# A change to a kernel

A Trainium2 kernel in raw Bass. Each change is traced through the code before it is run; then its result is given, and at the end why.

## The inputs

From the reference program:

~~~python
D_MODEL = 1024
BATCH = 1
SEQ = 512
DEPTH = 2
HEAD_DIM_ATTN = 64
N_HEADS_SB = 8
N_HEADS_DIL = 8
WIDTH_SB = N_HEADS_SB * HEAD_DIM_ATTN
WIDTH_DIL = N_HEADS_DIL * HEAD_DIM_ATTN
ATTN_WIDTH = WIDTH_SB + WIDTH_DIL
DIL_CONFIGS = ((128, 1), (512, 4), (2048, 16))
Q_BLOCK = 128
NUM_BUCKETS = 32
MAX_DISTANCE = 2048
N_HEADS_MLSTM = 8
HEAD_DIM_MLSTM = D_MODEL // N_HEADS_MLSTM
MLSTM_WIDTH = N_HEADS_MLSTM * HEAD_DIM_MLSTM
MLSTM_CHUNK = 128
CONV_WIDTH = 4
FORGET_BIAS_LO = 3.0
FORGET_BIAS_HI = 6.0
D_FF = 2816
N_EVEN = (DEPTH + 1) // 2
N_ODD = DEPTH // 2
EPS = 1e-6
RMS_EPS = 1e-6
LN_EPS = 1e-5
MIX_WIDTH = D_MODEL
POOL_WIDTH = MIX_WIDTH // 2
POOL_WINDOWS = (2, 4, 8, 16)
POOL_GROUPS = len(POOL_WINDOWS)
POOL_GROUP_DIM = POOL_WIDTH // POOL_GROUPS
SSM_WIDTH = MIX_WIDTH - POOL_WIDTH
SSM_GROUP_DIM = 16
SSM_GROUPS = SSM_WIDTH // SSM_GROUP_DIM
SSM_STATE = 64
DT_MIN = 0.001
DT_MAX = 0.1
CONV_CHANNELS = D_MODEL
CONV_KERNEL = 31
N_EVEN_2 = (DEPTH + 1) // 2
def setup_inputs(seed=0):
    out = dict(first_inputs(seed))
    for name, value in second_inputs(seed + 1).items():
        if name != "x":
            out[name + "_2"] = value
    return out
def setup_inputs(seed=0):
    import zlib
    import numpy as np
    out = dict(_drawn_inputs(seed))
    spreads = {}
    factors = {'mlstm_head_g': 21.919,
     'even_norm_2': 3.741,
     'pool_scale_2': 7.115,
     'ssm_log_dt_2': 41.688,
     'ssm_a_re_2': 64.0,
     'ssm_a_im_2': 37.752,
     'ssm_b_re_2': 55.376,
     'ssm_b_im_2': 50.432,
     'ssm_c_re_2': 54.648,
     'ssm_c_im_2': 51.72,
     'odd_norm_2': 4.361,
     'conv_b_2': 22.722,
     'conv_ln_g_2': 18.569,
     'conv_ln_b_2': 51.012}
    for name, (base, spread) in spreads.items():
        noise = np.random.default_rng([zlib.crc32(name.encode()), seed]).standard_normal(out[name].shape)
        drawn = base * np.exp(spread * noise) if base else spread * noise
        out[name] = jnp.asarray(drawn.astype(out[name].dtype))
    for name, factor in factors.items():
        out[name] = (out[name] * factor).astype(out[name].dtype)
    return out
~~~

## The kernel

This version passes the check below. Parts that the changes do not touch are left out, as marked.

~~~python
from contextlib import ExitStack
import numpy as np
import concourse.bass as bass
from concourse import mybir
F32 = mybir.dt.float32
F32R = mybir.dt.float32r
ALU = mybir.AluOpType
ACT = mybir.ActivationFunctionType
AX = mybir.AxisListType
P = 128
T = 512
D = 1024
KD = D // P
FF = 2816
KF = FF // P
DN = (8, 8, 6)
NB_BUCKETS = 32
RING = 4
SLOT = KD * P
AHEAD = RING - 1
HEADS = 8
EPS_RMS = 1e-6
EPS_LN = 1e-5
CONV_K = 31
PAD = CONV_K - 1
POOL_TAPS = 7
MCONV_K = 4
NSTATE_T = 16
STEP = 4
CH = 2 * 16
NCH = T // STEP
TWO_PI = 6.2831845
ROUND = 12582912.0
NEG = -1e30
STRIP_W = 5 * P
OFF = (0, 512, 896, 1152)
PACKED = 1280
SECTIONS = []
for _name, _kinds in (("ffn0", "f"), ("attn", "a"), ("ffn1", "f"), ("ffn2", "f"), ("mlstm", "m"),
                      ("ffn3", "f"), ("even", "e"), ("odd", "o")):
    SECTIONS += {
        "f": [(_name + ".gu", 2 * KF), (_name + ".dn", len(DN) * KD)],
        "a": [("attn.qk", 16), ("attn.v", 8), ("attn.out", 8)],
        "m": [("mlstm.qk", 16), ("mlstm.v", 8), ("mlstm.o", 8), ("mlstm.out", 8)],
        "e": [("even.in", 16), ("even.glu", 4), ("even.out", 8)],
        "o": [("odd.in", 24), ("odd.out", 8)],
    }[_kinds]
BLK, TILE = {}, {}
_b = _t = 0
for _name, _n in SECTIONS:
    BLK[_name], TILE[_name] = _b, _t
    _b += _n
    _t += KD if _name.endswith(("dn", "glu")) else _n
NBLK = dict(SECTIONS)
BLOCKS = _b
SPLIT = {}
_c = 0
for _name, _n in (("ffn0", 8), ("attn", 8), ("ffn1", 8), ("ffn2", 8), ("mlstm", 8), ("ffn3", 8), ("even", 8),
                  ("glu", 4), ("even.y", 8), ("odd", 8), ("odd.y", 8), ("final", 8)):
    SPLIT[_name] = _c
    _c += _n
TNO = {}
_c = 0
for _name, _n in SPLIT.items():
    TNO[_name] = _c
    _c += 0 if _name.startswith("ffn") else 4 if _name == "glu" else 8
POSTS = ["ffn0", "attn", "ffn1", "ffn2", "mlstm", "ffn3"]
FOLLOWS = {"ffn0": "attn", "attn": "ffn1", "ffn1": "ffn2", "ffn2": "mlstm", "mlstm": "ffn3", "ffn3": "even"}
EVENT = {"ffn0.pre": 0, "odd.pre": 2 * len(POSTS) + 1, "final": 2 * len(POSTS) + 2}
for _i, _name in enumerate(POSTS):
    EVENT[_name + ".post"] = 2 * _i + 1
    EVENT[FOLLOWS[_name] + ".pre"] = 2 * _i + 2
ADDED = {"ffn0.pre": 0, "odd.pre": 7 + 18 * len(POSTS), "final": 13 + 18 * len(POSTS)}
for _i, _name in enumerate(POSTS):
    ADDED[_name] = 7 + 18 * _i
VEC = {}
_c = 0
for _name, _n in (("norm_g", 96), ("even_norm", 8), ("odd_norm", 8), ("final_norm", 8), ("pool_scale", 4),
                  ("ssm_d", 4), ("conv_b", 8), ("ln_g", 8), ("ln_b", 8), ("head_g", 8), ("conv_w", 31 * 8),
                  ("mconv_w", 4 * 16), ("log_dt", 16), ("a_re", 16), ("a_im", 16), ("b_i", 1), ("b_f", 1)):
    VEC[_name] = _c
    _c += _n
NVEC = _c
GCOL = {"ffn0.pre": 0, "ffn0.post": 8, "attn.pre": 16, "attn.post": 24, "ffn1.pre": 32, "ffn1.post": 40,
        "ffn2.pre": 48, "ffn2.post": 56, "mlstm.pre": 64, "mlstm.post": 72, "ffn3.pre": 80, "ffn3.post": 88,
        "even.pre": VEC["even_norm"], "odd.pre": VEC["odd_norm"], "final": VEC["final_norm"]}
C_ID, C_TRI, C_ONE, C_INV = 0, P, 2 * P, 3 * P
NCONST = C_INV + 64
def skewed(scratch):
    w = HEADS * STRIP_W
    return bass.AP(tensor=scratch.tensor, offset=scratch.offset + w + P - 1,
                   ap=[[w - 1, P], [STRIP_W, HEADS], [1, T]])
def build(nc, x_in, weights, vecs, consts, rel_bias, buckets, w_gates, pool_w, bst, cst, scratch, turn, out):
    ctx = ExitStack()
    with ctx:
        def sem(name):
            return ctx.enter_context(nc.semaphore(name))
        def chunks(ap, n=None):
            return ap.rearrange("p (a n) -> p a n", n=n or T)
        def at(buf, i):
            return buf[:, bass.ds(i, 1), :].rearrange("p a n -> p (a n)")
        base = (nc.sbuf_base + 31) // 32 * 32
        X, XH, XL, HF, MIX = 0, 4096, 8192, 12288, 16384
        RAW = MIX + 24576
        WH = RAW + RING * SLOT
        REST = WH + RING * SLOT
        def place(name, col, cols, dtype=F32):
            return nc.alloc_sbuf_tensor_at(name + "_sb", [P, cols], dtype, offset=base + 4 * col)
        x = chunks(place("x", X, 4096)[:, :])
        xh = chunks(place("xh", XH, 4096, F32R)[:, :])
        xl = chunks(place("xl", XL, 4096, F32R)[:, :])
        xs = place("xs", XH, 8192)
        xh_f = xh.bitcast(F32)
        sq = chunks(xs[:, 0:4096])
        hf_f = place("hf", HF, 4096)
        hf = chunks(hf_f[:, :])
        mix = place("mix", MIX, 24576)
        hh = chunks(place("hh", MIX, KF * T, F32R)[:, :])
        hl = chunks(place("hl", MIX + KF * T, KF * T, F32R)[:, :])
        raw = chunks(place("raw", RAW, RING * SLOT)[:, :], SLOT)
        wh = chunks(place("wh", WH, RING * SLOT, F32R)[:, :], SLOT)
        wl = chunks(place("wl", RAW, RING * SLOT, F32R)[:, :], SLOT)
        wh_f, hh_f = wh.bitcast(F32), hh.bitcast(F32)
        rest = [REST]
        def sb(name, cols):
            rest[0] += cols
            return place(name, rest[0] - cols, cols)
        cst_sb = sb("consts", NCONST)
        vec = sb("vecs", (NVEC + 7) // 8 * 8)[:, 0:NVEC]
        rstd = sb("rstd", T)
        std = sb("std", T)
        acc = sb("acc", T)
        small = sb("small", 320)
        wg = sb("wg", KD * 2 * HEADS)
        pw = sb("pw", T)
        gain = sb("gain", 17 * NSTATE_T)
        def region0(start, n):
            return mix[:, start:start + n]
        sg = hf[:, 0:2, :]
        ht = hf[:, 2:4, :]
        ident = cst_sb[:, C_ID:C_ID + P]
        negtri = cst_sb[:, C_TRI:C_TRI + P]
        ones = cst_sb[:, C_ONE:C_ONE + P]
        negones = sb("negones", P)
        eps = sb("eps", 8)
        inv_d = sb("inv_d", 8)[:, 0:1]
        cols = sb("cols", 32)
        spare_cols = sb("spare_cols", 40)
        spare_next = [0]
        def unused():
            spare_next[0] += 1
            return spare_cols[:, spare_next[0] - 1:spare_next[0]]
        x_sq, root, rate_post, rate_pre, both = (cols[:, 4 * j:4 * j + 4] for j in range(5))
        diag_post, diag_pre = std, acc
        gauge = chunks(xs[:, :])
        gauge_mix = chunks(region0(0, 16 * T))
        gauge0 = chunks(region0(0, 8 * T))
        def region(start, n):
            return mix[:, start:start + n]
        qkT = chunks(region(0, 16 * T))
        va = chunks(region(8192, 4 * T))
        vd = chunks(region(10240, 4 * T))
        strip = chunks(region(12288, HEADS * T))
        mqk = chunks(region(0, 16 * T))
        mv = region(8192, 4 * D).rearrange("p (a n) -> p a n", n=D)
        sigo = chunks(region(12288, KD * T))
        uin = chunks(region(0, 8 * T))
        zin = chunks(region(4096, 8 * T))
        cos_f, sin_f, dec_f = (region(8192 + NSTATE_T * NCH * j, NSTATE_T * NCH) for j in range(3))
        ut_f = region(14336, NSTATE_T * NCH)
        lag_f = [region(16384 + 2048 * q, 2048) for q in range(2)]
        toep_f = region(20480, 2048)
        y_hi = chunks(place("y_hi", MIX + 10240, 4 * T, F32R)[:, :])
        y_lo = chunks(place("y_lo", MIX + 12288, 4 * T, F32R)[:, :])
        y_hi_f = y_hi.bitcast(F32)
        gpad = region(0, KD * (T + PAD)).rearrange("p (a n) -> p a n", n=T + PAD)
        cc = chunks(region(4608, KD * T))
        zz = chunks(region(8704, KD * T))
        banks = ctx.enter_context(nc.psum_tensor("banks", [P, 8, T], F32))
        lin = [banks[:, i, :] for i in range(4)]
        ps_n = banks[:, 7, :]
        w_loaded = [sem(f"w_loaded{i}") for i in range(RING)]
        x_loaded = [sem(f"x_loaded{i}") for i in range(KD)]
        cols_summed = sem("cols_summed")
        root_ready = sem("root_ready")
        diag_ready = sem("diag_ready")
        spread = sem("spread")
        line_out = sem("line_out")
        gates_loaded = sem("gates_loaded")
        h_mul = sem("h_mul")
        x_squared = sem("x_squared")
        fresh_ready = sem("fresh_ready")
        blocks_done = sem("blocks_done")
        tiles_freed = sem("tiles_freed")
        gate_act = sem("gate_act")
        in_loaded = sem("in_loaded")
        consts_loaded = sem("consts_loaded")
        squares = sem("squares")
        sumsq_ready = sem("sumsq_ready")
        acc_ready = sem("acc_ready")
        branch_sq = sem("branch_sq")
        gate_scaled = sem("gate_scaled")
        g_mul = sem("g_mul")
        tap_prod = sem("tap_prod")
        tap_sum = sem("tap_sum")
        std_ready = sem("std_ready")
        rstd_ready = sem("rstd_ready")
        xn_ready = sem("xn_ready")
        scaled = sem("scaled")
        x_ready = sem("x_ready")
        prep = sem("prep")
        prep_act = sem("prep_act")
        prep_pe = sem("prep_pe")
        strip_line = sem("strip_line")
        strip_out = sem("strip_out")
        strip_in = sem("strip_in")
        out_done = sem("out_done")
        pool_turn = sem("pool_turn")
        tab = sem("tab")
        tab_sin = sem("tab_sin")
        decay_set = sem("decay_set")
        gain_chain = sem("gain_chain")
        lag_b = sem("lag_b")
        b_kept = sem("b_kept")
        b_turned = sem("b_turned")
        b_taken = sem("b_taken")
        u_out = sem("u_out")
        u_in = sem("u_in")
        s_in = sem("s_in")
        s_step = sem("s_step")
        s_state = sem("s_state")
        lag_c = sem("lag_c")
        k_made = sem("k_made")
        k_taken = sem("k_taken")
        k_moved = sem("k_moved")
        y_made = sem("y_made")
        y_taken = sem("y_taken")
        y_out = sem("y_out")
        y_in = sem("y_in")
        w_hi = sem("w_hi")
        w_split = sem("w_split")
        t_ready = sem("t_ready")
        hi_ready = sem("hi_ready")
        h_hi = sem("h_hi")
        h_lo = sem("h_lo")
        a_oh = sem("a_oh")
        m_hh = sem("m_hh")
        m_out = sem("m_out")
        a_abs = sem("a_abs")
        a_ex = sem("a_ex")
        a_exp = sem("a_exp")
        a_ln = sem("a_ln")
        a_mx = sem("a_mx")
        a_odl = sem("a_odl")
        a_oev = sem("a_oev")
        a_oev2 = sem("a_oev2")
        a_osb = sem("a_osb")
        a_p = sem("a_p")
        a_rc = sem("a_rc")
        a_rl = sem("a_rl")
# ... lines 261 to 316 left out
        def g_of(name, c):
            col = GCOL[name] + c
            return vec[:, col:col + 1]
# ... lines 320 to 332 left out
        def first_high(act, b):
            act.wait_ge(w_loaded[b], 16)
            act.activation(wh[:, b, :], raw[:, b, :], ACT.Copy).then_inc(w_hi, 1)
        def first_low(eng, b):
            eng.wait_ge(w_hi, b + 1)
            eng.tensor_tensor(wl[:, b, :], raw[:, b, :], wh_f[:, b, :], ALU.subtract).then_inc(w_split, 1)
# ... lines 339 to 358 left out
        NMX, LSUM, RL = 288, 296, 304
        def col(c, n=16):
            return small[:, c:c + n]
# ... lines 362 to 365 left out
        LB = NB_BUCKETS + 1
# ... lines 367 to 400 left out
        def link(dve, ins):
            chain[0] += 1
            ins.then_inc(prep, 1)
            dve.wait_ge(prep, chain[0])
        def prep_vector(dve):
# ... lines 406 to 408 left out
            dve.memset(eps[:, 1:2], EPS_LN)
            dve.memset(negones[:, :], -1.0).then_inc(tiles_freed, FREE0)
            dve.memset(unused(), 0.0).then_inc(h_lo, 2)
            dve.memset(unused(), 0.0).then_inc(h_mul, 2)
# ... lines 413 to 421 left out
        def halve_vector(dve):
            for c in (8, 40, 56, 88):
                dve.tensor_scalar(vec[:, c:c + 8], vec[:, c:c + 8], 0.5, None, ALU.mult).then_inc(halved, 1)
# ... lines 425 to 480 left out
        def zcols(kb):
            return (banks[:, 0, :], banks[:, 1, 0:384], banks[:, 2, 0:256], banks[:, 2, 256:384])[kb]
        def packed(buf, kb):
            return buf[:, OFF[kb]:OFF[kb] + T - P * kb]
        def two(buf):
            return buf[:, 0:T], buf[:, T:PACKED].rearrange("p (a n) -> p a n", a=2)
# ... lines 487 to 512 left out
        def attention_tensor(pe):
            with pe.Fori(0, 4) as i:
                for e in range(2):
                    rows = slice(64 * e, 64 * e + 64)
                    u = 2 * i + e
                    def scores(qb):
                        pe.wait_ge(a_sadd, 4 * u + qb + 1)
                        pe.matmul(banks[:, 3 + qb % 2, 0:P * (qb + 1)], qdp[rows, P * qb:P * (qb + 1)],
                                  kdp[rows, 0:P * (qb + 1)], start=True, stop=True).then_inc(a_s, 1)
                    def turn(qb):
                        pe.wait_ge(a_p, 4 * u + qb + 1)
                        pe.wait_ge(a_tc, 4 * u + qb + 1)
                        for kb in range(qb + 1):
                            last = pe.transpose(banks[:, 5, P * kb:P * (kb + 1)],
                                                ssb[qb % 2][:, P * kb:P * (kb + 1)], ident)
                        last.then_inc(a_t, 1)
                    if e == 0:
                        pe.wait_ge(a_staged, i + 1)
                    pe.wait_ge(a_w, u + 1)
                    for kb in range(4):
                        last = pe.matmul(zcols(kb), kp[rows, P * kb:P * (kb + 1)], qp[rows, P * kb:T],
                                         start=(kb != 3), stop=False, skip_group_check=True)
                    last.then_inc(a_z, 1)
                    scores(0)
                    scores(1)
                    pe.wait_ge(a_sp, u + 1)
                    for kb in range(4):
                        dst = zcols(kb)
                        last = pe.matmul(dst, negtri, packed(sp_[e], kb), start=False, stop=(kb == 3),
                                         skip_group_check=True)
                        for later in range(kb + 1, 4):
                            last = pe.matmul(dst[:, P * (later - kb):T - P * kb], negones[:, :],
                                             packed(sp_[e], later), start=False, stop=True,
                                             skip_group_check=True)
                    last.then_inc(a_rc, 1)
                    turn(0)
                    scores(2)
                    turn(1)
                    scores(3)
                    turn(2)
                    pe.wait_ge(a_wm, u + 1)
                    pe.wait_ge(a_vst, i + 1)
                    if e == 0:
                        pe.wait_ge(a_oev, i + 1)
                    for kb in range(4):
                        last = pe.matmul(banks[rows, 6, P * kb:T], vp[:, P * kb + 64 * e:P * kb + 64 * e + 64],
                                         packed(wk[e], kb), start=(kb == 0), stop=(kb == 3),
                                         skip_group_check=True)
                    last.then_inc(a_osb, 1)
                    turn(3)
                    pe.wait_ge(a_tc, 4 * u + 5)
                    if e == 0:
                        pe.wait_ge(a_oev2, i + 1)
                    for kb in range(4):
                        last = pe.matmul(banks[rows, 7, P * kb:T], vdp[:, P * kb + 64 * e:P * kb + 64 * e + 64],
                                         packed(pT[e], kb), start=(kb == 0), stop=(kb == 3),
                                         skip_group_check=True)
                    last.then_inc(a_odl, 1)
            pe.wait_ge(a_oev, 5)
            pe.wait_ge(a_oev2, 5)
# ... lines 573 to 778 left out
            def link(ins):
                chain[0] += 1
                ins.then_inc(g_chain, 1)
                dve.wait_ge(g_chain, chain[0])
# ... lines 783 to 843 left out
        def mlstm_pool(pool):
# ... lines 845 to 848 left out
            with pool.Fori(0, 4) as i:
                for e in range(2):
                    u = 2 * i + e
                    pool.wait_ge(m_hid, u + 1)
                    pool.tensor_copy(ms_sel[e], ident[0:HEADS, bass.ds(u, 1)].to_broadcast([HEADS, P]))
                    pool.tensor_copy(ms_c[e].unsqueeze(2), ccols[:, :, bass.ds(u, 1)])
                    pool.tensor_copy(ms_g[e], vec[:, bass.ds(u + VEC["head_g"], 1)]).then_inc(m_staged, 1)
                for e in range(2):
# ... lines 857 to 878 left out
        GAIN_B, GAIN_C, DECAY = (0, 4 * NSTATE_T), (8 * NSTATE_T, 12 * NSTATE_T), 16 * NSTATE_T
        def by_tile(buf, n=NCH):
            return buf.rearrange("p (t n) -> p t n", n=n)
        def by_lag(buf):
            return buf.rearrange("p (t k c) -> p t k c", t=NSTATE_T, k=STEP)
        def tile_of(buf, n):
            return buf[:, NCH * n:NCH * (n + 1)]
# ... lines 886 to 888 left out
            def link(ins):
                made[0] += 1
                ins.then_inc(gain_chain, 1)
                dve.wait_ge(gain_chain, made[0])
            def lag_gain(at_, k):
                return gain[:, at_:at_ + STEP * NSTATE_T].rearrange("p (t k) -> p t k", k=STEP)[:, :, k]
# ... lines 895 to 914 left out
        def lagged_vector(dve, signal, dst, gains, src, tmp, second, n=0):
            def g(which):
                a = gains[which]
                return (gain[:, a:a + STEP * NSTATE_T].rearrange("p (t k) -> p t k", k=STEP).unsqueeze(3)
                        .to_broadcast([P, NSTATE_T, STEP, CH]))
            def v(which):
                return (src[which].rearrange("p (t c) -> p t c", c=CH).unsqueeze(2)
                        .to_broadcast([P, NSTATE_T, STEP, CH]))
            tt = dve.tensor_tensor
            tt(by_lag(dst[0]), g(0), v(0), ALU.mult).then_inc(signal, 1)
# ... lines 925 to 932 left out
        def tables_vector(dve):
            ts, tt = dve.tensor_scalar, dve.tensor_tensor
            dve.wait_ge(iota_ready, 1)
            shape = [P, NSTATE_T, NCH]
            tt(by_tile(sin_f), iota_t.unsqueeze(1).to_broadcast(shape), col(PHI).unsqueeze(2).to_broadcast(shape),
               ALU.mult).then_inc(tab, 1)
            dve.wait_ge(tab, 1)
# ... lines 940 to 946 left out
        def tables_scalar(act):
            act.wait_ge(tab, 5)
            act.activation(sin_f, sin_f, ACT.Sin, scale=TWO_PI)
            act.activation(cos_f, cos_f, ACT.Sin, scale=TWO_PI).then_inc(tab_sin, 1)
        def even_in_tensor(pe, first_three):
            name = "even.in"
            def dense(m):
                pe.wait_ge(w_split, BLK[name] + m + 1)
                if m >= 4:
                    pe.wait_ge(tiles_freed, FREE0 + TILE[name] + m - 3)
                block_mm(pe, lin[m % 4], m % 4, xh, xl)
# ... lines 958 to 1026 left out
        def even_tensor(pe):
            for g in range(4):
                pe.wait_ge(e_pool, g + 1)
                pe.wait_ge(y_taken, 4)
                if g >= 2:
                    pe.wait_ge(t_ready, TNO["even.y"] + g - 1)
                pe.matmul(banks[:, 4 + g % 2, :], pw[:, P * g:P * (g + 1)], r_pool[g], start=True,
                          stop=True).then_inc(e_pm, 1)
            pe.wait_ge(xn_ready, SPLIT["glu"] + 4)
            pe.wait_ge(tiles_freed, FREE0 + TILE["even.glu"])
            for b in range(4):
                pe.wait_ge(w_split, BLK["even.glu"] + b + 1)
                if b >= 2:
                    pe.wait_ge(tiles_freed, FREE0 + TILE["even.glu"] + 2 * b - 2)
                for vg in range(2):
                    for k in range(4):
                        last = product3(pe, lin[2 * (b % 2) + vg], b, 4 * vg + k, y_hi[:, k, :], y_lo[:, k, :],
                                        k == 0, k == 3)
                last.then_inc(blocks_done, 1)
# ... lines 1046 to 1197 left out
        def even_load(pool):
            for dst, src in ((b_raw[0], bst[0]), (b_raw[1], bst[1]), (c_raw[0], cst[0]), (c_raw[1], cst[1])):
                pool.dma_start(dst, src).then_inc(e_loaded, 16)
            pool.iota(iota_t, [[STEP, NCH]], base=0, channel_multiplier=0,
                      allow_small_or_imprecise_dtypes=True).then_inc(iota_ready, 1)
        def even_pool(pool):
            for s in range(1, 4):
                low_part(pool, "even.in", s)
            pool.memset(toep_f, 0.0)
            pool.tensor_copy(by_tile(dec_f), gain[:, DECAY:DECAY + NSTATE_T].unsqueeze(2)
                             .to_broadcast([P, NSTATE_T, NCH])).then_inc(decay_set, 1)
            pool.wait_ge(decay_set, 1)
            pool.memset(by_tile(dec_f)[:, :, 0:1], 0.0).then_inc(decay_set, 1)
# ... lines 1211 to 1231 left out
                act.dma_start(by_tile(y_back)[CH * j:CH * (j + 1), :, :],
                              turn[1, :, NCH * j:NCH * (j + 1)].rearrange("(bl c) n -> c bl n", c=CH)
                              ).then_inc(y_in, 16)
        sig_o = chunks(region(12800, KD * T))
        mean = region(16896, T)
        tap_acc = sig_o
        taps = [region(17408 + T * j, T) for j in range(POOL_TAPS)]
        def odd_tensor(pe):
            for c in range(KD):
                pe.wait_ge(o_conv, c + 3)
                last = pe.matmul(banks[:, 6, :], ones, cc[:, c, :], start=(c == 0), stop=(c == KD - 1))
            last.then_inc(o_sum, 1)
            sumsq_of(pe, squares, 0)
        def odd_scalar(act):
            act.wait_ge(o_v, 1)
            def gate_and_taps(i):
                for s in range(2):
                    if s or not isinstance(i, int):
                        high_part(act, "odd.in", 2 * s, 4 * i)
                    high_part(act, "odd.in", 2 * s + 1, 4 * i)
                    act.wait_ge(blocks_done, BLK["odd.in"] + 2 * s + 2 + 4 * i)
                    g = gpad[:, bass.ds(2 * i + s, 1), PAD:PAD + T].rearrange("p a n -> p (a n)")
                    act.activation(g, lin[2 * s], ACT.Copy)
                    act.activation(at(sig_o, 2 * i + s), lin[2 * s + 1], ACT.Sigmoid).then_inc(tiles_freed, 2)
                    act.wait_ge(g_mul, 2 * i + s + 1)
                    act.wait_ge(tap_sum, POOL_TAPS * (2 * i + s) + 1)
                    for j in range(POOL_TAPS):
                        tap = CONV_K - POOL_TAPS + j
                        g = gpad[:, bass.ds(2 * i + s, 1), tap:tap + T].rearrange("p a n -> p (a n)")
                        w = vec[:, bass.ds(2 * CONV_K * i + (VEC["conv_w"] + CONV_K * s + tap), 1)]
                        act.activation(taps[j], g, ACT.Copy, scale=w).then_inc(tap_prod, 1)
            gate_and_taps(0)
            with act.Fori(1, 4) as i:
                gate_and_taps(i)
            with act.Fori(0, 2) as i:
                for m in range(4):
                    high_part(act, "odd.in", m, 4 * i + 16)
                    act.wait_ge(blocks_done, BLK["odd.in"] + 17 + m + 4 * i)
                    act.activation(at(zz, 4 * i + m), lin[m], ACT.Silu).then_inc(tiles_freed, 1)
            for c in range(KD):
                act.wait_ge(o_cen, c + 2)
                act.activation(sq[:, c, :], cc[:, c, :], ACT.Square).then_inc(squares, 1)
            take_std(act, "odd.ln")
            for c in range(KD):
                act.wait_ge(o_n, c + 1)
                b = VEC["ln_b"] + c
                act.activation(cc[:, c, :], cc[:, c, :], ACT.Silu, bias=vec[:, b:b + 1]).then_inc(o_s, 1)
            split_high(act, "odd.y")
            for s in range(NBLK["odd.out"]):
                high_part(act, "odd.out", s % 4, s - s % 4)
        def odd_vector(dve):
            ts, tt, stt = dve.tensor_scalar, dve.tensor_tensor, dve.scalar_tensor_tensor
            dve.memset(gpad[:, :, 0:PAD], 0.0).then_inc(o_v, 1)
            dve.memset(mean[:, 0:8], 0.0).then_inc(o_conv, 2)
            dve.wait_ge(o_v, 1)
            cw = VEC["conv_w"]
            with dve.Fori(0, 4) as i:
                own = CONV_K - POOL_TAPS
                gs = [gpad[:, bass.ds(2 * i + s, 1), :].rearrange("p a n -> p (a n)") for s in range(2)]
                cs_ = [banks[:, 4 + s, :] for s in range(2)]
                for tap in range(own):
                    for s in range(2):
                        w = vec[:, bass.ds(2 * CONV_K * i + (cw + CONV_K * s + tap), 1)]
                        if tap == 0:
                            dve.wait_ge(g_mul, 2 * i + s + 1)
                            dve.wait_ge(o_conv, 2 * i + s + 1)
                            ts(cs_[s], gs[s][:, 0:T], w, vec[:, bass.ds(2 * i + (VEC["conv_b"] + s), 1)],
                               ALU.mult, ALU.add).then_inc(o_v, 1)
                        else:
                            dve.wait_ge(o_v, 2 * own * i + 2 * (tap - 1) + s + 2)
                            stt(cs_[s], gs[s][:, tap:tap + T], w, cs_[s], ALU.mult, ALU.add).then_inc(o_v, 1)
                for s in range(2):
                    dve.wait_ge(o_v, 2 * own * i + 2 * (own - 1) + s + 2)
                    dve.wait_ge(tap_sum, POOL_TAPS * (2 * i + s + 1) + 1)
                    tt(at(cc, 2 * i + s), cs_[s], at(tap_acc, 2 * i + s), ALU.add).then_inc(o_conv, 1)
            dve.wait_ge(o_sum, 1)
            ts(mean, banks[:, 6, :], 1.0 / D, None, ALU.mult).then_inc(o_cen, 1)
            dve.wait_ge(o_cen, 1)
            for c in range(KD):
                tt(cc[:, c, :], cc[:, c, :], mean, ALU.subtract).then_inc(o_cen, 1)
            norm_stats(dve, "odd.ln")
            for c in range(KD):
                b = VEC["ln_g"] + c
                stt(cc[:, c, :], cc[:, c, :], vec[:, b:b + 1], rstd[:, :], ALU.mult, ALU.mult).then_inc(o_n, 1)
            for c in range(KD):
                dve.wait_ge(o_s, c + 1)
                tt(hf[:, c, :], cc[:, c, :], zz[:, c, :], ALU.mult).then_inc(t_ready, 1)
            residual(dve, "odd.out", "final")
        def take_std(act, name):
            act.wait_ge(sumsq_ready, 1)
            act.activation(std[:, :], ps_n, ACT.Sqrt, bias=eps[:, 1:2], scale=1.0 / D).then_inc(std_ready, 1)
        def norm_stats(dve, name):
            dve.wait_ge(std_ready, 1)
            dve.reciprocal(rstd[:, :], std[:, :]).then_inc(rstd_ready, 1)
            dve.wait_ge(rstd_ready, 1)
        def sumsq_of(pe, signal, base, buf=sq):
            for c in range(KD):
                pe.wait_ge(signal, base + c + 1)
                last = pe.matmul(ps_n, ones, buf[:, c, :], start=(c == 0), stop=(c == KD - 1))
            last.then_inc(sumsq_ready, 1)
        sums = [banks[:, 6, 0:4], banks[:, 2, 0:4], banks[:, 2, 4:8]]
        kept = [cols[:, 20:24], cols[:, 24:28]]
        S0, SG, SP = (0, 1), (2, 3), (4, 5)
        TOTAL = (6, 7, 8)
        def col_sum(pe, dst, chunk, first, last):
            for s in range(4):
                mm = pe.matmul(dst[:, s:s + 1], chunk[:, P * s:P * (s + 1)], inv_d, start=(first and s == 0),
                               stop=last, skip_group_check=True)
            return mm
        def spread_rate(pe, event, diag, bank):
            for s in range(4):
                pe.wait_ge(diag_ready, 4 * event + s + 1)
                last = pe.matmul(banks[:, bank, P * s:P * (s + 1)], ones, diag[:, P * s:P * (s + 1)], start=True,
                                 stop=True, skip_group_check=True)
            last.then_inc(spread, 1)
        def branch_tensor(pe, name):
            p = POSTS.index(name)
            buf = gauge if name.startswith("ffn") else gauge_mix
            event = EVENT[name + ".post"]
            pe.wait_ge(acc_ready, ADDED[name] + 18)
            col_sum(pe, sums[0], buf[:, TOTAL[0], :], True, False)
            pe.wait_ge(branch_sq, 24 * p + 22)
            col_sum(pe, sums[0], buf[:, S0[1], :], False, True).then_inc(cols_summed, 1)
            col_sum(pe, sums[1], buf[:, TOTAL[1], :], True, False)
            col_sum(pe, sums[2], buf[:, TOTAL[2], :], False, False)
            spread_rate(pe, event, diag_post, 7)
            pe.wait_ge(branch_sq, 24 * p + 23)
            col_sum(pe, sums[1], buf[:, SG[1], :], False, True)
            pe.wait_ge(tiles_freed, FREE0 + TILE[name + (".dn" if name.startswith("ffn") else ".out")] + KD)
            col_sum(pe, sums[2], buf[:, SP[1], :], False, True).then_inc(cols_summed, 1)
        def square_tensor(pe, name):
            event = EVENT[name]
            whole = name == "ffn0.pre"
            pe.wait_ge(acc_ready, ADDED[name] + (7 if whole else 6))
            mm = col_sum(pe, sums[0], acc, True, whole)
            if not whole:
                pe.wait_ge(x_squared, 16 if name == "odd.pre" else 24)
                mm = col_sum(pe, sums[0], hf[:, KD - 1, :], False, True)
            mm.then_inc(cols_summed, 1)
        def root_scalar(act, event, src):
            act.activation(root, src, ACT.Sqrt, bias=eps[:, 0:1]).then_inc(root_ready, 1)
        def rate_vector(dve, event, rate, diag):
            dve.wait_ge(root_ready, event + 1)
            link(dve, dve.reciprocal(rate, root))
            for s in range(4):
                dve.tensor_scalar(diag[:, P * s:P * (s + 1)], ident, rate[:, s:s + 1], None,
                                  ALU.mult).then_inc(diag_ready, 1)
        def product3(pe, dst, q, t, in_hi, in_lo, first, last):
            cols = slice(t * P, (t + 1) * P)
            pe.matmul(dst, wh[:, q, cols], in_hi, start=first, stop=False)
            pe.matmul(dst, wl[:, q, cols], in_hi, start=False, stop=False)
            return pe.matmul(dst, wh[:, q, cols], in_lo, start=False, stop=last)
        def block_mm(pe, dst, q, hi, lo, n=KD, k0=0, total=KD):
            for k in range(n):
                last = product3(pe, dst, q, k, hi[:, k0 + k, :], lo[:, k0 + k, :], k0 + k == 0,
                                k0 + k == total - 1)
            last.then_inc(blocks_done, 1)
        block = ctx.enter_context(nc.Block())
        @block.sync
        def _(sp):
            sp.dma_start(vec[:, :], vecs).then_inc(in_loaded, 16)
            def load(i, s):
                sp.dma_start(raw[:, s, :], weights[bass.ds(4 * i + s, 1)].rearrange("b p n -> (b p) n")
                             ).then_inc(w_loaded[s], 16)
            for c in range(KD):
                sp.dma_start(x[:, c, :], x_in[:, c, :]).then_inc(x_loaded[c], 16)
                if c < 3:
                    load(0, c)
            sp.dma_start(cst_sb[:, :], consts).then_inc(consts_loaded, 16)
            load(0, 3)
            def loads(lo, hi):
                if hi // RING > lo // RING:
                    with sp.Fori(lo // RING, hi // RING) as i:
                        for s in range(RING):
                            sp.wait_ge(blocks_done, 4 * i + s - 3)
                            load(i, s)
            def some(blocks):
                for b in blocks:
                    sp.wait_ge(blocks_done, b - 3)
                    load(b // RING, b % RING)
            first = BLK["even.in"]
            loads(RING, first + 8)
            some(range(first + 8, first + 9))
            turn_u(sp)
            some(range(first + 9, first + 12))
            loads(first + 12, BLOCKS)
            for c in range(KD):
                sp.wait_ge(t_ready, TNO["final"] + c + 1)
                sp.dma_start(out[:, c, :], hf[:, c, :]).then_inc(out_done, 16)
            sp.wait_ge(out_done, 16 * KD)
        @block.tensor
        def _(pe):
            def first_three(name, key):
                pe.wait_ge(tiles_freed, FREE0 + TILE[name])
                for k in range(KD):
                    pe.wait_ge(hi_ready, SPLIT[key] + k + 1)
                    for s in range(3):
                        if k == 0:
                            pe.wait_ge(w_split, BLK[name] + s + 1)
                        tile = slice(k * P, (k + 1) * P)
                        pe.matmul(lin[s], wh[:, s, tile], xh[:, k, :], start=(k == 0), stop=False)
                        pe.matmul(lin[s], wl[:, s, tile], xh[:, k, :], start=False, stop=False)
                    pe.wait_ge(xn_ready, SPLIT[key] + k + 1)
                    for s in range(3):
                        tile = slice(k * P, (k + 1) * P)
                        last = pe.matmul(lin[s], wh[:, s, tile], xl[:, k, :], start=False, stop=(k == KD - 1))
                        if k == KD - 1:
                            last.then_inc(blocks_done, 1)
            def linear(name, key=None, amid=None):
                if key:
                    first_three(name, key)
                    if amid:
                        amid(pe)
                    pe.wait_ge(w_split, BLK[name] + 4)
                    block_mm(pe, lin[3], 3, xh, xl)
                with pe.Fori(1 if key else 0, NBLK[name] // 4) as i:
                    for s in range(4):
                        pe.wait_ge(w_split, BLK[name] + s + 1 + 4 * i)
                        pe.wait_ge(tiles_freed, FREE0 + TILE[name] + 4 * i + s - 3)
                        block_mm(pe, lin[s], s, xh, xl)
            def token_major(name):
                for half in range(2):
                    pe.wait_ge(tiles_freed, FREE0 + TILE[name] + 4 * half)
                    for b in range(4):
                        pe.wait_ge(w_split, BLK[name] + 4 * half + b + 1)
                        for kk in range(2):
                            k = 2 * b + kk
                            cols = slice(kk * T, (kk + 1) * T)
                            for t in range(4):
                                tok = slice(t * P, (t + 1) * P)
                                pe.matmul(lin[t], xh[:, k, tok], wh[:, b, cols], start=(k == 0), stop=False)
                                pe.matmul(lin[t], xh[:, k, tok], wl[:, b, cols], start=False, stop=False)
                                last = pe.matmul(lin[t], xl[:, k, tok], wh[:, b, cols], start=False,
                                                 stop=(k == 7))
                        last.then_inc(blocks_done, 1)
            def ffn(name, idx):
                gu, dn_ = name + ".gu", name + ".dn"
                first_three(gu, name)
                if idx == 0:
                    pe.wait_ge(consts_loaded, 16)
                    square_tensor(pe, "ffn0.pre")
                spread_rate(pe, EVENT[name + ".pre"], diag_pre, 6)
                pe.wait_ge(w_split, BLK[gu] + 4)
                block_mm(pe, lin[3], 3, xh, xl)
                if idx == 0:
                    strip_tensor(pe)
                with pe.Fori(1, KF // 2) as i:
                    for s in range(4):
                        pe.wait_ge(w_split, BLK[gu] + s + 1 + 4 * i)
                        if s % 2 == 0:
                            pe.wait_ge(tiles_freed, FREE0 + TILE[gu] + 4 * i + s - 2)
                        block_mm(pe, lin[s], s, xh, xl)
                pe.wait_ge(h_lo, 2 + KF * idx + 16)
                with pe.Fori(0, 2) as i:
                    for m in range(4):
                        pe.wait_ge(tiles_freed, FREE0 + TILE[dn_] + 4 * i + m - 3)
                        k0 = 0
                        for j, n in enumerate(DN):
                            pe.wait_ge(w_split, BLK[dn_] + 3 * m + j + 1 + 12 * i)
                            if j == 2 and m == 0:
                                pe.wait_ge(h_lo, 2 + KF * (idx + 1))
                            block_mm(pe, lin[m], (3 * m + j) % 4, hh, hl, n=n, k0=k0, total=KF)
                            k0 += n
                branch_tensor(pe, name)
            ffn("ffn0", 0)
            spread_rate(pe, EVENT["attn.pre"], diag_pre, 6)
            linear("attn.qk", "attn")
            token_major("attn.v")
            attention_tensor(pe)
            pe.wait_ge(tiles_freed, FREE0 + TILE["attn.out"])
            linear("attn.out")
            branch_tensor(pe, "attn")
            ffn("ffn1", 1)
            ffn("ffn2", 2)
            spread_rate(pe, EVENT["mlstm.pre"], diag_pre, 6)
            linear("mlstm.qk", "mlstm", gates_tensor)
            token_major("mlstm.v")
            pe.wait_ge(tiles_freed, FREE0 + TILE["mlstm.o"])
            linear("mlstm.o")
            mlstm_tensor(pe)
            linear("mlstm.out")
            branch_tensor(pe, "mlstm")
            ffn("ffn3", 3)
            spread_rate(pe, EVENT["even.pre"], diag_pre, 6)
            even_in_tensor(pe, first_three)
            even_tensor(pe)
            linear("even.out", "even.y")
            square_tensor(pe, "odd.pre")
            spread_rate(pe, EVENT["odd.pre"], diag_post, 7)
            linear("odd.in", "odd")
            odd_tensor(pe)
            linear("odd.out", "odd.y")
            square_tensor(pe, "final")
            spread_rate(pe, EVENT["final"], diag_post, 7)
        @block.scalar
        def _(act):
            def branch_out(name):
                p = POSTS.index(name)
                per = NBLK[name + ".dn" if name.startswith("ffn") else name + ".out"] // KD
                section = name + (".dn" if per > 1 else ".out")
                buf = gauge if per > 1 else gauge_mix
                act.activation(unused(), inv_d, ACT.Sqrt)
                if p == 0:
                    act.wait_ge(halved, 4)
                for m in range(KD):
                    for j in range(per):
                        b = per * m + j
                        high_part(act, section, b % 4, b - b % 4)
                    act.wait_ge(blocks_done, BLK[section] + per * (m + 1))
                    if m >= 2:
                        act.wait_ge(acc_ready, ADDED[name] + 3 * max(1, m - 2))
                    g = g_of(name + ".post", m)
                    act.activation(buf[:, S0[m % 2], :], lin[m % 4], ACT.Square).then_inc(branch_sq, 1)
                    act.activation(buf[:, SG[m % 2], :], lin[m % 4], ACT.Square, scale=g).then_inc(branch_sq, 1)
                    act.activation(hf[:, m, :], lin[m % 4], ACT.Copy, scale=g).then_inc(branch_sq, 1)
                act.wait_ge(cols_summed, EVENT[name + ".post"] + 1)
                root_scalar(act, EVENT[name + ".post"], sums[0])
                if not FOLLOWS[name].startswith("ffn"):
                    act.wait_ge(fresh_ready, p + 2)
                    root_scalar(act, EVENT[name + ".post"] + 1, x_sq)
            def split_x(name):
                event = EVENT[name + ".pre"]
                if event:
                    act.wait_ge(cols_summed, event + 1)
                for c in range(KD):
                    if name == "ffn0":
                        act.wait_ge(x_loaded[c], 16)
                        if c == 0:
                            act.wait_ge(in_loaded, 16)
                    else:
                        act.wait_ge(x_ready, 8 * (event // 2 - 1) + c + 1)
                    g = g_of(name + ".pre", c)
                    act.activation(hf[:, c, :], x[:, c, :], ACT.Copy, scale=g)
                    act.activation(xh[:, c, :], x[:, c, :], ACT.Copy, scale=g).then_inc(hi_ready, 1)
                    if name == "ffn0" and c < 3:
                        first_high(act, c)
                    if c == 4:
                        high_part(act, name + ".gu", 0)
                        if event:
                            act.wait_ge(fresh_ready, event // 2 + 1)
                            root_scalar(act, event, x_sq)
            def square_x(n, section):
                act.activation(unused(), inv_d, ACT.Sqrt)
                for c in range(KD):
                    act.wait_ge(tiles_freed, FREE0 + TILE[section] + c + 1)
                    act.activation(hf[:, c, :], x[:, c, :], ACT.Square).then_inc(x_squared, 1)
            def ffn(name, idx):
                gu = name + ".gu"
                def silu(i, s):
                    act.wait_ge(gate_scaled, KF * idx + 2 * i + s + 1)
                    act.activation(sg[:, s, :], sg[:, s, :], ACT.Silu).then_inc(gate_act, 1)
                def hidden_high(i, s):
                    act.wait_ge(h_mul, KF * idx + 2 * i + s + 3)
                    act.activation(at(hh, 2 * i + s), ht[:, s, :], ACT.Copy).then_inc(h_hi, 1)
                if idx == 0:
                    for c in range(KD):
                        act.activation(gauge0[:, c, :], x[:, c, :], ACT.Square).then_inc(x_squared, 1)
                    act.wait_ge(fresh_ready, 1)
                    root_scalar(act, 0, x_sq)
                    strip_scalar(act)
                    credits_scalar(act)
                silu(0, 0)
                high_part(act, gu, 1)
                hidden_high(0, 0)
                high_part(act, gu, 2)
                silu(0, 1)
                high_part(act, gu, 3)
                hidden_high(0, 1)
                with act.Fori(1, KF // 2) as i:
                    for s in range(2):
                        high_part(act, gu, 2 * s, 4 * i)
                        silu(i, s)
                        high_part(act, gu, 2 * s + 1, 4 * i)
                        hidden_high(i, s)
                if idx == 0:
                    strip_copies(act)
                    rates_scalar(act)
                branch_out(name)
            act.dma_start(bk[0:LB, :], buckets).then_inc(strip_line, 16)
            act.dma_start(rb[0:NB_BUCKETS, :], rel_bias).then_inc(strip_line, 16)
            act.dma_start(wg[:, :], w_gates).then_inc(gates_loaded, 16)
            act.dma_start(pw[:, :], pool_w).then_inc(gates_loaded, 16)
            split_x("ffn0")
            ffn("ffn0", 0)
            split_high(act, "attn", "attn.qk")
            attention_in_scalar(act)
            attention_scalar(act)
            branch_out("attn")
            split_x("ffn1")
            ffn("ffn1", 1)
            split_x("ffn2")
            ffn("ffn2", 2)
            split_high(act, "mlstm", "mlstm.qk")
            mlstm_scalar(act)
            branch_out("mlstm")
            split_x("ffn3")
            ffn("ffn3", 3)
            split_high(act, "even", "even.in")
            even_scalar(act)
            square_x(0, "even.out")
# ... lines 1632 to 1670 left out
                def move(c):
                    if c >= 2:
                        dve.wait_ge(x_ready, scale_x + c - 1)
                    dve.tensor_tensor(shift(c), hf[:, c, :], banks[:, 7, :], ALU.mult).then_inc(scaled, 1)
                def add(c):
                    dve.wait_ge(scaled, scale_x + c + 1)
                    dve.tensor_tensor(x[:, c, :], x[:, c, :], shift(c), ALU.add).then_inc(x_ready, 1)
                def norm(c):
                    dve.wait_ge(x_ready, scale_x + c + 1)
                    dve.scalar_tensor_tensor(hf[:, c, :], x[:, c, :], g_of(nxt + ".pre", c), banks[:, 6, :],
                                             ALU.mult, ALU.mult).then_inc(t_ready, 1)
# ... lines 1682 to 1715 left out
            def ffn(name, idx):
                gu = name + ".gu"
                event = EVENT[name + ".pre"]
                if idx == 0:
                    for c in range(1, KD):
                        add_square(dve, "ffn0.pre", c)
                    dve.wait_ge(cols_summed, 1)
                    dve.tensor_copy(x_sq, sums[0]).then_inc(fresh_ready, 1)
                    rate_vector(dve, 0, rate_pre, diag_pre)
                    credits_vector(dve)
                dve.wait_ge(spread, event + 1)
                link(dve, dve.tensor_copy(rstd[:, :], banks[:, 6, :]))
                with dve.Fori(0, KF // 2) as i:
                    for s in range(2):
                        n = 2 * i + (KF * idx + s)
                        dve.wait_ge(blocks_done, BLK[gu] + 4 * i + 2 * s + 1)
                        dve.wait_ge(h_mul, n + 1)
                        dve.tensor_tensor(sg[:, s, :], lin[2 * s], rstd[:, :], ALU.mult).then_inc(gate_scaled, 1)
                        dve.wait_ge(blocks_done, BLK[gu] + 4 * i + 2 * s + 2)
                        dve.wait_ge(h_lo, n + 1)
                        dve.tensor_tensor(ht[:, s, :], lin[2 * s + 1], rstd[:, :], ALU.mult).then_inc(tiles_freed, 2)
                        dve.wait_ge(gate_act, n + 1)
                        dve.wait_ge(tiles_freed, FREE0 + TILE[gu] + 4 * i + 2 * s + 2)
                        dve.tensor_tensor(ht[:, s, :], ht[:, s, :], sg[:, s, :], ALU.mult).then_inc(h_mul, 1)
                if idx == 0:
                    halve_vector(dve)
                    rates_vector(dve)
                    dve.wait_ge(halved, 4)
                if idx == 3:
                    gains_vector(dve)
                post(name)
# ... lines 1747 to 1765 left out
            def ffn(name, idx):
                gu = name + ".gu"
                def hidden_low(i, s):
                    pool.wait_ge(h_hi, KF * idx + 2 * i + s + 1)
                    pool.sem_inc(pool_turn, 1)
                    pool.tensor_tensor(at(hl, 2 * i + s), ht[:, s, :], at(hh_f, 2 * i + s),
                                       ALU.subtract).then_inc(h_lo, 1)
                if idx == 0:
                    pool.wait_ge(w_split, 3)
                split_low(pool, name, section=gu)
                low_part(pool, gu, 1)
                hidden_low(0, 0)
                low_part(pool, gu, 2)
                low_part(pool, gu, 3)
                hidden_low(0, 1)
                with pool.Fori(1, KF // 2) as i:
                    for s in range(2):
                        low_part(pool, gu, 2 * s, 4 * i)
                        low_part(pool, gu, 2 * s + 1, 4 * i)
                        hidden_low(i, s)
                low_parts(pool, name + ".dn")
# ... lines 1787 to 1803 left out
            def gated(i, s):
                pool.wait_ge(tiles_freed, FREE0 + TILE["odd.in"] + 4 * i + 2 * s + 2)
                pool.sem_inc(pool_turn, 1)
                g = gpad[:, bass.ds(2 * i + s, 1), PAD:PAD + T].rearrange("p a n -> p (a n)")
                pool.tensor_tensor(g, g, at(sig_o, 2 * i + s), ALU.mult).then_inc(g_mul, 1)
# ... lines 1809 to 1831 left out
def bucket(d):
    if d < 16:
        return d
    return min(16 + int(np.log(d / 16) / np.log(2048 / 16) * 16), NB_BUCKETS - 1)
# ... lines 1836 to 1852 left out
def kernel(**inputs):
# ... lines 1854 to 1856 left out
    def blocks(w):
        k, n = w.shape
        return w.reshape(k // P, P, n // P, P).transpose(2, 1, 0, 3).reshape(n // P, P, k)
    def row_blocks(w):
        return w.reshape(4, 2, P, T).transpose(0, 2, 1, 3).reshape(4, P, 2 * T)
    def pairs(u, v):
        return np.stack([u, v], 1).reshape(-1, *u.shape[1:])
    def ffn(layer, j):
        w8.append(pairs(blocks(a["ffn_w_gate"][layer, j]), blocks(a["ffn_w_up"][layer, j])))
        down = np.zeros((KD, P, len(DN) * SLOT), np.float32)
        down[:, :, 0:FF] = blocks(a["ffn_w_down"][layer, j])
        w8.append(down.reshape(KD, P, len(DN), SLOT).transpose(0, 2, 1, 3).reshape(-1, P, SLOT))
# ... lines 1869 to 1898 left out
    def per_channel(v):
        return v.reshape(-1, P).T
    def per_state(v):
        return np.broadcast_to(v.reshape(32, -1), (32, 64)).reshape(NSTATE_T, P).T
# ... lines 1903 to 1931 left out
    args = [nc.dram_tensor(k, v.shape, F32, kind="ExternalInput").ap() for k, v in arrays.items()]
    scratch = nc.dram_tensor("scratch", (P + 1, HEADS * STRIP_W), F32, kind="Internal").ap()
    turn = nc.dram_tensor("turn", (2, T, T), F32, kind="Internal").ap()
    out = nc.dram_tensor("out", (P, KD, T), F32, kind="ExternalOutput").ap()
# ... lines 1936 to 1939 left out
~~~

## The check

Each version is built for the chip and then run in the instruction-level simulator with its race detector on. The run must end, and the outputs must be finite and agree with the reference within bounds. A version can fail by a data race, a semaphore race, a deadlock, NaN or inf, wrong values, a read of memory that it has not written, or a refusal by the build. The simulator fills memory that was never written with NaN and refuses most reads of bytes that still belong to an earlier tile.

## Change 1, to the kernel above

~~~diff
--- before.py
+++ after.py
@@ -141,7 +141,9 @@
         ident = cst_sb[:, C_ID:C_ID + P]
         negtri = cst_sb[:, C_TRI:C_TRI + P]
         ones = cst_sb[:, C_ONE:C_ONE + P]
+        negones_col = rest[0]
         negones = sb("negones", P)
+        still = place("still", negones_col, P, F32R)
         eps = sb("eps", 8)
         inv_d = sb("inv_d", 8)[:, 0:1]
         cols = sb("cols", 32)
@@ -1344,6 +1346,10 @@
                 last = pe.matmul(banks[:, bank, P * s:P * (s + 1)], ones, diag[:, P * s:P * (s + 1)], start=True,
                                  stop=True, skip_group_check=True)
             last.then_inc(spread, 1)
+        def keep_busy(pe, n):
+            for _ in range(n):
+                pe.matmul(lin[0], still[:, :], still[:, :].unsqueeze(1).to_broadcast([P, 4, P]), start=True,
+                          stop=True)
         def branch_tensor(pe, name):
             p = POSTS.index(name)
             buf = gauge if name.startswith("ffn") else gauge_mix
@@ -1352,13 +1358,19 @@
             col_sum(pe, sums[0], buf[:, TOTAL[0], :], True, False)
             pe.wait_ge(branch_sq, 24 * p + 22)
             col_sum(pe, sums[0], buf[:, S0[1], :], False, True).then_inc(cols_summed, 1)
+            keep_busy(pe, 1)
             col_sum(pe, sums[1], buf[:, TOTAL[1], :], True, False)
+            keep_busy(pe, 2)
             col_sum(pe, sums[2], buf[:, TOTAL[2], :], False, False)
+            keep_busy(pe, 3)
             spread_rate(pe, event, diag_post, 7)
+            keep_busy(pe, 2)
             pe.wait_ge(branch_sq, 24 * p + 23)
             col_sum(pe, sums[1], buf[:, SG[1], :], False, True)
             pe.wait_ge(tiles_freed, FREE0 + TILE[name + (".dn" if name.startswith("ffn") else ".out")] + KD)
+            keep_busy(pe, 1)
             col_sum(pe, sums[2], buf[:, SP[1], :], False, True).then_inc(cols_summed, 1)
+            keep_busy(pe, 8)
         def square_tensor(pe, name):
             event = EVENT[name]
             whole = name == "ffn0.pre"
@@ -1494,7 +1506,9 @@
                             k0 += n
                 branch_tensor(pe, name)
             ffn("ffn0", 0)
+            keep_busy(pe, 8)
             spread_rate(pe, EVENT["attn.pre"], diag_pre, 6)
+            keep_busy(pe, 6)
             linear("attn.qk", "attn")
             token_major("attn.v")
             attention_tensor(pe)
@@ -1503,7 +1517,9 @@
             branch_tensor(pe, "attn")
             ffn("ffn1", 1)
             ffn("ffn2", 2)
+            keep_busy(pe, 8)
             spread_rate(pe, EVENT["mlstm.pre"], diag_pre, 6)
+            keep_busy(pe, 6)
             linear("mlstm.qk", "mlstm", gates_tensor)
             token_major("mlstm.v")
             pe.wait_ge(tiles_freed, FREE0 + TILE["mlstm.o"])
@@ -1512,7 +1528,9 @@
             linear("mlstm.out")
             branch_tensor(pe, "mlstm")
             ffn("ffn3", 3)
+            keep_busy(pe, 8)
             spread_rate(pe, EVENT["even.pre"], diag_pre, 6)
+            keep_busy(pe, 6)
             even_in_tensor(pe, first_three)
             even_tensor(pe)
             linear("even.out", "even.y")
~~~

### Trace

1. Hunks in order.
 - Allocation: `negones_col = rest[0]` is taken before `negones = sb("negones", P)`; `still = place("still", negones_col, P, F32R)` names the same 512 bytes per partition again.
 - New `keep_busy(pe, n)`: n matmuls into `lin[0]` (PSUM bank 0, 512 columns), both operands from `still`, start and stop both set, no semaphore.
 - `branch_tensor`: bursts of 1, 2, 3, 2, 1 and 8.
 - Main PE program: 8 before and 6 after `spread_rate` for attn.pre, mlstm.pre and even.pre.

2. Address of `still`. `sb` adds to `rest[0]` and then places at `rest[0] - cols`, so `negones` starts at the old `rest[0]`, which is `negones_col`. The two names coincide and `eps` follows at +128 columns as before. No SBUF growth. Aliased placement is already in use: `raw` and `wl` both sit at `RAW`, and `xs` covers `xh` and `xl`.

3. Who writes those bytes? Under the name `still`, nobody. Under `negones`, `dve.memset(negones[:, :], -1.0).then_inc(tiles_freed, FREE0)`. The bytes are all written, 128 columns over all partitions. Does that precede the first read? The first `keep_busy` lies in `branch_tensor(pe, "ffn0")`. Earlier in the PE queue, `first_three` runs `pe.wait_ge(tiles_freed, FREE0 + TILE[name])` with `TILE["ffn0.gu"] = 0`. The increment of FREE0 sits on the memset itself and fires at completion. By the `branch_tensor` wait, `tiles_freed` is far higher still. No printed line writes that range afterwards, so a NaN read or a race on these bytes does not arise if memory is tracked by bytes.

4. Is an F32 memset read as F32R legal for the matmul? The value -1.0 is exact at any reduced mantissa, so the number is unharmed. In the rest of the code every F32R operand (`wh`, `wl`, `xh`, `hh`, `y_hi`) is a tensor placed as F32R; the printed writes to `wh`, `wl`, `xh`, `hh` and `hl` go through the F32R name, while the writers of `y_hi` are left out. A builder that traces an F32R operand to a rounding producer would find no writer for the name `still`. The Trainium skill does not say that such a check exists, so this stays an unresolved build risk.

5. Shapes. Stationary `still[:, :]` is [128, 128]: K = 128, M = 128. Moving is [128, 4, 128] with a zero step on the 4, 512 elements per partition. Output is `banks[:, 0, :]`, [128, 512] fp32 = 2048 bytes, exactly one bank, within the limit the Trainium skill's PSUM page gives. Partition comes from dim 0 on every operand and the repeat is a read. Output rank 2 against moving rank 3 has equal element counts. A check of equal ranks is not visible in the printed lines.

6. Bank 0 before the first burst, ffn0, p = 0. Down tiles m = 0..7 use `lin[m % 4]`, so bank 0 last held m = 4. ACT reads it three times, ending at `branch_sq` 3·4 + 3 = 15. Is it free when `keep_busy(pe, 1)` issues? The PE has passed `pe.wait_ge(branch_sq, 24 * p + 22)`. Count 22 is the first square of m = 7; ACT is strict FIFO, so increments 13 to 15 completed before. A middle case, mlstm at p = 4: the wait is 96 + 22 = 118, and tile 4's reads end at 96 + 15 = 111. The last, ffn3 at p = 5: 142 against 135.

7. Could DVE or Pool also read bank 0 for m = 4? Pool cannot touch PSUM. `post` is partly left out, so DVE readers are not all visible. The printed ACT lines evacuate each tile three ways: S0, SG and `hf`. The existing `col_sum(pe, sums[1], ..., True, False)` already writes bank 2, the home of later tile m = 6, at the same point and ahead of the `tiles_freed` wait. If DVE read tiles in order, a clash with m = 6 would show there first. That supports the claim without proving it for unseen lines.

8. Accumulation groups. `sums[0]` is in bank 6, `sums[1]` and `sums[2]` share bank 2, and `spread_rate` writes bank 7 or 6. A start on bank 0 clears written bits over bank 0 only, by the Trainium skill's PSUM page. Open sums in bank 2 survive the bursts between their halves: `sums[1]` opens, bursts of 2, 3 and 2 follow, then it closes with its bits untouched. Bank 0's own group was closed by m = 4's last product, and each filler opens and closes itself.

9. Concurrent readers during bursts. ACT may be reading bank 3 (m = 7) and then `sums[0]` in bank 6; DVE uses banks 2 to 7. None is bank 0. The 8 after `cols_summed` and the 8 + 6 around attn.pre's spread also touch only bank 0, while `move` and `norm` read banks 7 and 6. No conflict.

10. What follows each burst on PE? For ffn1, `first_three` rewrites `lin[0]` with start = (k == 0). For attn.pre, `linear("attn.qk", "attn")` does the same through `first_three`; mlstm likewise. For even, `even_in_tensor(pe, first_three)` is partly hidden but receives `first_three`. PE matmuls complete in program order, so the junk, every element 128, is overwritten before any `blocks_done` announces bank 0. Could a reader have been released early? Readers of new `lin[0]` contents wait on `blocks_done`, which the fillers do not increment.

11. First-use leftovers: `strip_tensor` uses PSUM in ffn0, and its consumer `strip_scalar(act)` is issued before `branch_out(name)` on ACT, hence before `branch_sq` 22. `rates_vector` precedes `post` on DVE. On the PE side, `gates_tensor` runs inside `linear`, after the bursts. The attention and mLSTM uses of bank 0 precede their output linear, which rewrites bank 0 anyway.

12. Semaphores and progress. The fillers neither wait nor signal, so every count in `tiles_freed`, `cols_summed` and `spread` is unchanged. No new wait means no new cycle; the bursts only delay PE.

13. Weighing: ordering, banks, values and counts close on printed lines. The riskiest new access is the read of `still`, written only under `negones` as F32. Its order is closed by `first_three`'s wait on `tiles_freed`; its build legality is not closed by any line. The second risk is an unseen DVE read of bank 0 in `post`, made unlikely by the bank 2 write at the same place. The forecast is a pass, with a build refusal over the F32R operand as the main alternative.

Verdict before the run: it passes the check (chance of passing: 75 in 100).

### Result

The version read memory that it had not written, or went out of bounds.

~~~text
RuntimeError: Attempt to read data for sbuf tensor still_sb_70 (id: 27) accessed memory that's potentially conflicting with
  - negones_sb_69 (line 108, 
~~~

## Trying a fix

The message says that a read of `still_sb_70` touched bytes in conflict with `negones_sb_69`; "line 108" stands in the entry for `negones_sb_69`, and the text is cut there. `place("still", negones_col, P, F32R)` makes a second tensor over the same 128 columns, but the only printed write is `dve.memset(negones[:, :], -1.0)`. So the bytes belong to `negones` when `keep_busy` first reads `still`. Step 3 made its answer depend on tracking by bytes alone; the conflict also goes by tensor. The wait on `tiles_freed` cannot cure that. The repair must write through `still`, and later F32 reads must be views of that tensor. The code does this already: `wl` is written over `raw`, and `wh_f` is a bitcast of `wh`. A separate buffer would cost 128 more columns. No other printed line repeats the slip.

~~~diff
--- before.py
+++ after.py
@@ -143,6 +143,7 @@
         ones = cst_sb[:, C_ONE:C_ONE + P]
         negones_col = rest[0]
-        negones = sb("negones", P)
+        negones_src = sb("negones", P)
         still = place("still", negones_col, P, F32R)
+        negones = still[:, :].bitcast(F32)
         eps = sb("eps", 8)
         inv_d = sb("inv_d", 8)[:, 0:1]
@@ -193,4 +194,5 @@
         x_squared = sem("x_squared")
         fresh_ready = sem("fresh_ready")
+        negones_set = sem("negones_set")
         blocks_done = sem("blocks_done")
         tiles_freed = sem("tiles_freed")
@@ -410,5 +412,7 @@
             dve.memset(eps[:, 0:1], EPS_RMS)
             dve.memset(eps[:, 1:2], EPS_LN)
-            dve.memset(negones[:, :], -1.0).then_inc(tiles_freed, FREE0)
+            dve.memset(negones_src[:, :], -1.0).then_inc(negones_set, 1)
+            dve.wait_ge(negones_set, 1)
+            dve.tensor_copy(still[:, :], negones_src[:, :]).then_inc(tiles_freed, FREE0)
             dve.memset(unused(), 0.0).then_inc(h_lo, 2)
             dve.memset(unused(), 0.0).then_inc(h_mul, 2)
~~~

The copy makes `still` the last writer, and both the fillers and the attention products then read that tensor. The new semaphore orders memset before copy, and `tiles_freed` still rises by `FREE0` in all, now after the copy. No SBUF column is added. The copy also gives the F32R operand an F32R producer. Left over are one more semaphore, hidden uses of `negones`, and a bank 0 fault in later bursts that the first error hid; a pass is likely. Chance of passing: 84 in 100.

The patched version passed the check.

The run confirms that the patched program ends clean with F32R fillers; it was not run on a chip. Copy, wait and semaphore only quiet the check, since the same -1.0 stood there before. "The repair must write through `still`" is too strong: one tensor with a bitcast view, as `xh` has in `xh_f`, would by the same rule need no second writer. The change is kept whole, and the price is one DVE copy and one semaphore.

## Why change 1 failed

The rule is the check's: it "refuses most reads of bytes that still belong to an earlier tile". The message names both tensors, and the passing run bears out that bytes belong to the tensor last written there: two names still cover the columns, and the last write before the read has moved to `still`. Before the change only one name covered these columns.

By the printed lines a chip would read -1.0 in every element, written before PE passes its `tiles_freed` wait, and bank 0 is overwritten later: the fault is the checker's only.

The trace in hindsight. Step 3 went wrong. It found that under `still` "nobody" writes the bytes, then closed on "if memory is tracked by bytes", although the check says that most reads of bytes belonging to an earlier tile are refused. Step 2 had prepared this with "Aliased placement is already in use: `raw` and `wl`", without examining what protects those aliases: PE reads `wl` after `eng.tensor_tensor(wl[:, b, :], ...)` has written it under its own name. `still` is the one alias that the printed lines show to be read under a name never written.

Step 4 left the F32R operand as a build risk. The failing version already reached a read in the simulator with no writer under `still`, so a missing producer was not what stopped it. The patched version writes `still` as F32R, so it does not test a plain F32 memset read through an F32R view. The rank difference of step 5 stands in the patched version and passes. Step 13 named the right access as riskiest but looked for a build refusal. The `branch_sq` counts of step 6 recount correctly.

To carry over. When a change places a second tensor over bytes that another tensor owns, check before each read, under either name, that the bytes were last written through the tensor that is read; if the second name is only a reinterpretation, look for a `bitcast` view of the owner instead of a new allocation.
